# A change to a kernel

A Trainium2 kernel in raw Bass. Each change is traced through the code before it is run; then its result is given, and at the end why.

## The inputs

From the reference program:

~~~python
D_MODEL = 2048
BATCH = 1
SEQ = 256
DEPTH = 1
CHUNK = 64
Q_BLOCK = 128
ROPE_THETA = 10000.0
EPS = 1e-6
MIX_WIDTH = D_MODEL
HEAD_DIM = 128
A_WIDTH = MIX_WIDTH // 2
B_WIDTH = MIX_WIDTH - A_WIDTH
A_HEADS = A_WIDTH // HEAD_DIM
B_HEADS = B_WIDTH // HEAD_DIM
IDX_HEADS = 16
IDX_DIM = 64
TOPK_MAX = 256
SPLITS = (A_WIDTH, A_WIDTH, A_WIDTH, A_WIDTH, IDX_HEADS * IDX_DIM, IDX_DIM, IDX_HEADS,
          B_WIDTH, B_WIDTH, B_WIDTH, B_WIDTH)
N_IN = sum(SPLITS)
GRID_W = 64
N_Q_HEADS = 8
N_KV_HEADS = 2
Q_PER_KV = N_Q_HEADS // N_KV_HEADS
ATTN_W = N_Q_HEADS * HEAD_DIM
KV_W = N_KV_HEADS * HEAD_DIM
HYENA_W = D_MODEL - ATTN_W
HYENA_GROUPS = 8
HYENA_ORDER = 2
SHORT_TAPS = 3
FILTER_EMB = 33
FILTER_HIDDEN = 64
DECAY_TARGET = 1e-2
FAST_DECAY_PCT = 0.3
SLOW_DECAY_PCT = 1.5
IN_W = (HYENA_ORDER + 1) * HYENA_W + ATTN_W + 2 * KV_W + 2 * D_MODEL
D_FF = -(-8 * D_MODEL // (3 * 256)) * 256
_drawn_inputs = setup_inputs
def setup_inputs(seed=0):
    out = dict(first_inputs(seed))
    for name, value in second_inputs(seed + 1).items():
        if name != "x":
            out[name + "_2"] = value
    return out
def setup_inputs(seed=0):
    import zlib
    import numpy as np
    out = dict(_drawn_inputs(seed))
    spreads = {}
    factors = {'ada_b': 3.035,
     'norm_g': 7.099,
     'q_norm_g': 8.0,
     'k_norm_g': 8.0,
     'idx_k_norm_g': 8.0,
     'hgrn_lb_logits': 8.0,
     'hgrn_norm_g': 26.101,
     'b_gate_2': 64.0,
     'hy_conv_b_2': 51.432,
     'flt_b1_2': 64.0,
     'flt_b2_2': 64.0,
     'flt_b3_2': 64.0,
     'flt_freq_2': 64.0,
     'q_norm_g_2': 46.018,
     'k_norm_g_2': 37.933,
     'mix_norm_g_2': 3.631,
     'flt_w1_2': 8.0,
     'flt_w2_2': 8.0,
     'flt_w3_2': 8.0,
     'flt_w4_2': 8.0,
     'ffn_norm_g_2': 8.0}
    for name, (base, spread) in spreads.items():
        noise = np.random.default_rng([zlib.crc32(name.encode()), seed]).standard_normal(out[name].shape)
        drawn = base * np.exp(spread * noise) if base else spread * noise
        out[name] = jnp.asarray(drawn.astype(out[name].dtype))
    for name, factor in factors.items():
        out[name] = (out[name] * factor).astype(out[name].dtype)
    return out
~~~

## The kernel

This version passes the check below. Parts that the changes do not touch are left out, as marked.

~~~python
import math
from contextlib import ExitStack
import numpy as np
import concourse.bass as bass
from concourse import mybir
from concourse.alu_op_type import AluOpType as ALU
F32 = mybir.dt.float32
F32R = mybir.dt.float32r
I32 = mybir.dt.int32
ACT = mybir.ActivationFunctionType
AX = mybir.AxisListType
P = 128
SEQ = 256
TT = SEQ // P
D = 2048
KT = D // P
# ... lines 17 to 21 left out
IDX_H, IDX_D = 16, 64
# ... lines 23 to 29 left out
HY = 1024
# ... lines 31 to 58 left out
C_NORM, C_MIX, C_FFN, C_CW, C_CB, C_HB, C_AB = 0, KT, 2 * KT, 3 * KT, P, P + 24, P + 32
# ... lines 60 to 75 left out
LEAD = 3
STREAMS = ("v", "x1", "x0")
# ... lines 78 to 83 left out
STREAM_AT = ((10, 12, 18, 20), (26, 28, 34, 36), (42, 44, 50, 52))
# ... lines 85 to 111 left out
    def part(self, j, n=0):
# ... lines 113 to 118 left out
    def step(self, part, share=1e9):
# ... lines 120 to 132 left out
def build(nc, a, out):
    Gemm.chunks = Gemm.groups_before = 0
    ctx = ExitStack()
    with ctx:
# ... lines 137 to 151 left out
        cols = sb("cols", [P, 2 * P])
# ... lines 153 to 174 left out
        xtmp = sb("xtmp", [P, 4, SEQ])
# ... lines 176 to 235 left out
        lb, lb_tmp = proj[:, :, I_Q:I_Q + A_W], xtmp[:].rearrange("p a n -> p (a n)")
# ... lines 237 to 250 left out
        sn_filter = xtmp[:].rearrange("p a n -> p (a n)")[:, 0:5 * P].rearrange("p (a n) -> p a n", a=5)
# ... lines 252 to 255 left out
        proj2 = sb("proj2", [P, TT, N_IN2], F32, st)
# ... lines 257 to 268 left out
        decay = proj2[:, :, B_G:B_G + HY]
        kc_f, ks_f = (proj2[:, :, B_G + (2 + q) * HY:B_G + (3 + q) * HY] for q in range(2))
        z_tok = proj2[:, :, 0:HY]
        x0T = [proj2[:, c // 4, HY + (c % 4) * SEQ:HY + (c % 4) * SEQ + SEQ] for c in range(8)]
        q2T, k2T, v2 = (proj2[:, :, c:] for c in (B_Q, B_K, B_V))
        w4 = gate
        dft_t = gate[:, 0:2 * TT * SEQ].rearrange("p (a t n) -> p a t n", a=2, t=TT)
        merged = proj2[:, :, 0:D]
        y_t = [proj2[:, c // 4, D + (c % 4) * SEQ:D + (c % 4) * SEQ + SEQ] for c in range(8)]
# ... lines 278 to 292 left out
        v_chain, a_chain = sem("v_chain"), sem("a_chain")
# ... lines 294 to 309 left out
        def later(parts):
            return [p + LEAD for p in parts]
# ... lines 312 to 352 left out
        def multiply_group(pe, gm, j, stat, before=None, beside=None):
# ... lines 354 to 357 left out
            for n in range(gm.parts):
# ... lines 359 to 364 left out
                for i in range(HT):
                    k = HT * n + i
                    x_hi, x_lo = stat(k, j)
                    for t in range(TT):
                        tok = slice(t * P, t * P + P)
                        for q, (l, r) in enumerate(((x_hi, hi), (x_hi, lo), (x_lo, hi))):
# ... lines 371 to 375 left out
        def multiply(pe, gm, stat, before=None, beside=None):
# ... lines 377 to 379 left out
        used = {"v": sem("used_v"), "a": sem("used_a")}
        units, count = {}, {"v": 0, "a": 0}
        order = []
        seen = {"v": 0, "a": 0}
        def bank(pe, key, reader):
            u = len(order)
            if u >= len(pm):
                r, n = order[u - len(pm)]
                pe.wait_ge(used[r], n)
            count[reader] += 1
            order.append((reader, count[reader]))
            assert key not in units, key
            units[key] = (u, reader, count[reader])
            return pm[u % len(pm)]
        def content(eng, key, reader=None):
            u, r, n = units[key]
            if reader is not None:
                assert r == reader and seen[r] == n - 1, (key, r, n, seen)
                seen[r] = n
            eng.wait_ge(filled, u + 1)
            return pm[u % len(pm)]
        signals = {}
        def sig(name):
            if name not in signals:
                signals[name] = sem(name)
            return signals[name]
# ... lines 406 to 427 left out
        def _(pe):
            def mm(o, l, r, start=True, stop=True, **kw):
                return nc.tensor.matmul(o, l, r, start=start, stop=stop, **kw)
            def drained(key):
                _, r, n = units[key]
                pe.wait_ge(used[r], n)
            def turn_unit(name, src, u):
                b = bank(pe, (name, u), "v")
                for k in (2 * u, 2 * u + 1):
                    for t in range(TT):
                        i = nc.tensor.transpose(b[:, ((k % 2) * TT + t) * P:((k % 2) * TT + t + 1) * P],
                                                src[:, t, k * P:k * P + P], ident[:])
                i.then_inc(filled, 1)
            def turn_rows(name, src, k_tiles):
                for u in range(k_tiles // 2):
                    turn_unit(name, src, u)
            def turning(parts):
                todo = [(name, src, u) for name, src, k_tiles in parts for u in range(k_tiles // 2)]
# ... lines 446 to 481 left out
            def turn_heads_unit(name, src, u, reader):
                b = bank(pe, (name, u), reader)
                for h in (2 * u, 2 * u + 1):
                    for t in range(TT):
                        o = ((h % 2) * TT + t) * P
                        i = nc.tensor.transpose(b[:, o:o + P], src[:, t, h * HD:h * HD + HD], ident[:])
                i.then_inc(filled, 1)
            def recurrence():
# ... lines 490 to 497 left out
                for q, (n, t) in enumerate(((0, 0), (0, 1), (1, 0), (1, 1))):
# ... lines 499 to 511 left out
            def turn_scaled(n):
                for x, (name, src) in enumerate((("qa", qa), ("ka", ka), ("qb", proj[:, :, R_Q:R_Q + A_W]))):
                    for u in (2 * n, 2 * n + 1):
                        yield TURN_AT[n] + x
                        pe.wait_ge(sig("scaled"), 8 * (n + 1))
                        turn_heads_unit(name, src, u, "a")
# ... lines 518 to 573 left out
            def attend_beside():
                for x, (name, c0) in enumerate((("q", A_Q), ("k", A_K))):
# ... lines 576 to 609 left out
            def block_one():
# ... lines 611 to 613 left out
                for u, p in enumerate(MIX_PARTS):
# ... lines 615 to 617 left out
            def rows_turned(name, src, at, ready):
                for u, p in enumerate(at):
                    yield p
                    ready(u)
                    turn_unit(name, src, u)
# ... lines 623 to 629 left out
            def i2(p):
                return g_i2.part(0) + p
            def filter_spectrum():
                for n in range(2):
                    yield i2(LAYER_AT[n])
                    pe.wait_ge(sig(f"sin{n + 1}"), 1)
                    mm(bank(pe, ("layer", n), "v")[:, 0:P], w23[:, n], h3T[:]).then_inc(filled, 1)
                for i in range(4 * TT):
                    yield i2(TAPS_AT + i // 2)
# ... lines 639 to 644 left out
                yield i2(NORM_AT)
# ... lines 646 to 651 left out
                for i in range(8):
                    yield i2(SPEC_AT + i)
# ... lines 654 to 662 left out
            def hyena():
                for x, name in enumerate(STREAMS):
                    for u, p in enumerate(STREAM_AT[x]):
                        yield i2(p)
                        evacuated(pe, g_i2, 2 * x + u // 2)
                        turn_unit(name, proj2[:, :, PLACE_I2[2 * x]:], u)
                for t in range(TT):
                    yield i2(Z_AT + t)
                    pe.wait_ge(sig("z_ready"), 1)
                    for u in range(2):
                        b = bank(pe, ("z", t, u), "a")
                        for c in range(4):
                            m = nc.tensor.transpose(b[:, c * P:c * P + P], y_t[4 * u + c][:, t * P:t * P + P], ident[:])
                        m.then_inc(filled, 1)
                for i in range(8):
                    yield i2(ZSPEC_AT + i)
# ... lines 679 to 685 left out
                for c in range(8):
                    yield i2(CONV_AT + c)
# ... lines 688 to 692 left out
                    for j, src in ((0, kc_f), (1, ks_f)):
                        for m_ in range(TT):
                            m = mm(b[:, 0:SEQ], src[:, m_, c * P:c * P + P], dft_t[:, j, m_], start=(q == 0), stop=(q == 3))
                            q += 1
                    m.then_inc(filled, 1)
            def attend_second():
                for u in range(NH // 2 + 1):
                    yield i2(QK2_AT + u // 2 if u < NH // 2 else QK2_AT + 3)
# ... lines 701 to 710 left out
                for i in range(n + 6):
                    yield i2(AT2_AT + i)
# ... lines 713 to 732 left out
                for u in range(NH // 2):
                    yield i2(YA_AT + u)
# ... lines 735 to 765 left out
            pe.sem_inc(sig("act_used"), 2)
# ... lines 767 to 780 left out
        def _(dve):
            v = nc.vector
            links = [0]
            def link(ins):
                links[0] += 1
                ins.then_inc(v_chain, 1)
                dve.wait_ge(v_chain, links[0])
            def drained(key):
                _, r, n = units[key]
                dve.wait_ge(used[r], n)
            def turned_by(key):
                dve.wait_ge(filled, units[key][0] + 1)
# ... lines 793 to 826 left out
            def halves_of(name, k_tiles, k0, scale=None, shift=None):
                def lows_of(u):
                    for k in (2 * u, 2 * u + 1):
                        dve.wait_ge(sig("x_hi"), turned[0] + k + 1)
                        i = v.tensor_tensor(h_lo[:, k0 + k], xtmp[:, k % 4], h_hi[:, k0 + k].bitcast(F32), ALU.subtract)
                        i.then_inc(*((used["v"], 1) if k % 2 else (sig("lo_step"), 1)))
# ... lines 833 to 835 left out
                for u in range(n + 1):
                    if u < n:
                        b = content(dve, (name, u))
                        for k in (2 * u, 2 * u + 1):
# ... lines 840 to 842 left out
                            src = b[:, (k % 2) * SEQ:(k % 2) * SEQ + SEQ]
                            if scale is None:
                                i = v.tensor_copy(xtmp[:, k % 4], src)
                            elif shift is None:
                                i = v.tensor_scalar(xtmp[:, k % 4], src, scale(k), None, ALU.mult)
                            else:
                                i = v.tensor_scalar(xtmp[:, k % 4], src, scale(k), shift(k), ALU.mult, ALU.add)
                            i.then_inc(sig("x_tmp"), 1)
                    if u >= 1:
                        content(dve, (name, u - 1), "v")
# ... lines 853 to 857 left out
            def tile_lows(name, at, k0=0, scale=None):
                base = tiles[0]
                tiles[0] += len(at)
                for u, p in enumerate(at):
                    yield p
                    b = content(dve, (name, u), "v")
                    dve.wait_ge(sig("tile_hi"), base + u + 1)
                    k = k0 + 2 * u
                    if scale is None:
                        i = v.tensor_tensor(h_lo[:, k:k + 2], b[:, :].rearrange("p (k n) -> p k n", k=2),
                                            h_hi[:, k:k + 2].bitcast(F32), ALU.subtract)
                    else:
                        for q in range(2):
                            i = v.scalar_tensor_tensor(h_lo[:, k + q], b[:, q * SEQ:q * SEQ + SEQ], scale(2 * u + q),
                                                       h_hi[:, k + q].bitcast(F32), ALU.mult, ALU.subtract)
                    i.then_inc(used["v"], 1)
# ... lines 874 to 902 left out
            def normalise(name):
# ... lines 904 to 910 left out
                dve.sem_inc(sig(name + "_rows"), 1)
            def head_scale(name, src, n, d):
                m = hs[:, 0:2, 0:n]
                dve.wait_ge(sig(name + "_sq"), 1)
                link(v.tensor_reduce(m, src.rearrange("p t (h d) -> p t h d", d=d), AX.X, ALU.add))
# ... lines 916 to 919 left out
            flat_tmp = xtmp[:].rearrange("p a n -> p (a n)")
# ... lines 921 to 961 left out
            dve.sem_inc(gate_used, 2)
            dve.wait_ge(sig("rows_clear"), 3)
            v.tensor_copy(cols[:, 0:P], content(dve, "ra", "v")[:, 0:P]).then_inc(used["v"], 1)
            v.tensor_copy(cols[:, P:2 * P], content(dve, "rb", "v")[:, 0:P]).then_inc(used["v"], 1)
            v.tensor_copy(w1T[:, 0, 0:EMB], content(dve, "w1", "v")[:, 0:EMB]).then_inc(used["v"], 1)
# ... lines 967 to 972 left out
            dve.sem_inc(sig("w1_split"), 1)
# ... lines 974 to 1032 left out
            link(v.tensor_tensor(mod_cols[:], mod_bank[:, 0:2 * KT], cols[:, C_AB:C_AB + 2 * KT], ALU.add))
            link(v.scalar_tensor_tensor(g_col[:], mod_cols[:, KT:2 * KT], 1.0, cols[:, C_NORM:C_NORM + KT], ALU.add, ALU.mult))
# ... lines 1035 to 1053 left out
            def recurrence():
# ... lines 1055 to 1061 left out
                yield D_AT[0] + LEAD
# ... lines 1063 to 1066 left out
                for m, (n, t) in enumerate(((0, 0), (0, 1), (1, 0), (1, 1))):
                    yield D_AT[m] + 2 * LEAD
# ... lines 1069 to 1072 left out
                    for q, (o, x) in enumerate(((qa[:, t, c], qc), (ka[:, t, c], kc[:, t, c]), (qc, qc), (kc[:, t, c], kc[:, t, c]))):
# ... lines 1074 to 1077 left out
                for h in range(NH + 1):
                    if h < NH:
                        yield HEAD_AT + 2 * h + LEAD
                        b = content(dve, ("ds", h, 0), "v")
                        b1 = content(dve, ("ds", h, 1))
# ... lines 1083 to 1088 left out
                        i.then_inc(used["v"], 1)
                        drained(("ds", h, 0))
                        content(dve, ("ds", h, 1), "v")
                        dve.sem_inc(used["v"], 1)
                        dve.sem_inc(sig("state_ready"), 1)
                        b = content(dve, ("aT", h), "v")
# ... lines 1095 to 1098 left out
                        i.then_inc(used["v"], 1)
                        drained(("aT", h))
                        dve.sem_inc(sig("a_ready"), 1)
                    if h >= 1:
                        yield HEAD_AT + 2 * h + 1 + LEAD
                        b = content(dve, ("oT", h - 1), "v")
                        v.tensor_copy(heads(proj, R_Q)[:, :, h - 1], b[:, 0:TT * HD].rearrange("p (t d) -> p t d", d=HD))\
                         .then_inc(used["v"], 1)
                drained(("oT", NH - 1))
                dve.sem_inc(sig("or_ready"), 1)
                for t in range(TT):
                    yield OUT_AT + LEAD - 1 + t
# ... lines 1111 to 1113 left out
                yield OUT_AT + LEAD + 3
# ... lines 1115 to 1117 left out
                for t in range(TT):
                    for h in range(NH):
# ... lines 1120 to 1123 left out
                        if h % 4 == 3:
                            yield OUT_AT + LEAD + 4 + 2 * t + h // 4
                dve.wait_ge(v_chain, links[0])
            def index():
                n = 0
                for t in range(TT):
                    nk = P * (t + 1)
                    if t == 0:
                        yield INDEX_AT[1] + LEAD
                        dve.wait_ge(sig("adm_in"), 16)
                    for j in range(IDX_H // 2):
                        yield INDEX_AT[1 + t] + j + LEAD
# ... lines 1136 to 1148 left out
                    for r in range(TOPK // 8):
                        if r % 2 == 0:
                            yield INDEX_AT[1 + t] + IDX_H // 2 + LEAD + r // 2
                        link(v.max(top8[:, t], w))
                        link(v.match_replace(w, top8[:, t], w, REPLACED))
                    yield INDEX_AT[1 + t] + IDX_H // 2 + LEAD + TOPK // 16
# ... lines 1155 to 1157 left out
                for j in range(ADA_GATE):
                    yield INDEX_AT[2] + IDX_H // 2 + 2 + j // 2 + LEAD
                    v.tensor_copy(gate[:, j * GW:j * GW + GW], content(dve, ("gate", j), "v")[:, :]).then_inc(used["v"], 1)
                    yield 0.7
            def attend_beside():
                n = len(AT_STEPS)
                for i in range(n + 6):
                    yield AT_AT + i + LEAD
                    if i < n:
                        t, h = AT_STEPS[i]
                        nk = at_keys(i)
                        b = content(dve, ("at1", "s", i), "v")
# ... lines 1170 to 1172 left out
                        v.scalar_tensor_tensor(s, b[:, 0:nk], hs[:, t, h:h + 1], sel_add[:, t, 0:nk], ALU.mult, ALU.add)\
                         .then_inc(used["v"], 1)
                        drained(("at1", "s", i))
                        v.tensor_reduce(nm[:, i:i + 1], s, AX.X, ALU.max, negate=True).then_inc(sig("at1_scores"), 1)
                    if i >= 6:
                        x = i - 6
                        t, h = AT_STEPS[x]
                        b = content(dve, ("at1", "o", x), "v")
# ... lines 1181 to 1183 left out
                        v.scalar_tensor_tensor(heads(proj, A_Q)[:, t, h], b[:, 0:HD], rs[:, x:x + 1],
                                               heads(proj, A_G)[:, t, h], ALU.mult, ALU.mult).then_inc(used["v"], 1)
                        if x in (n // 2 - 1, n - 1):
                            drained(("at1", "o", x))
                            dve.sem_inc(sig("mix_a"), 1)
# ... lines 1189 to 1192 left out
            def turn_tables():
                for w in range(2):
                    g = gains[:, w].unsqueeze(1).to_broadcast([P, TT, HD]).rearrange("p t (a h) -> p t a h", a=2)
                    for q, x in enumerate((cos_q, sin_q)):
# ... lines 1197 to 1202 left out
            def rotate_gained(x, w, t):
                n = x.shape[-2]
                t1, t2 = (flat_tmp[:, q * GW:q * GW + n * HD].rearrange("p (n a h) -> p n a h", n=n, a=2) for q in range(2))
                for q, o in enumerate((t1, t2)):
# ... lines 1207 to 1215 left out
            def queries_and_keys():
# ... lines 1217 to 1226 left out
                yield HEAD_AT + 2 * NH + 1 + LEAD + 1
                for r in range(2):
                    link(v.tensor_copy(rp1[:, :, r * IDX_D:r * IDX_D + IDX_D], ki[:, :, 0]))
                dve.sem_inc(sig("ki_roped"), 1)
# ... lines 1231 to 1237 left out
                dve.sem_inc(sig("qi_roped"), 1)
                yield from turn_tables()
                for x, (c0, j0) in enumerate(((A_Q, IN_Q), (A_K, IN_K))):
# ... lines 1241 to 1250 left out
                    if x == 0:
                        link(v.tensor_scalar(m, m, HD ** -0.5, None, ALU.mult))
                        dve.sem_inc(sig("qk_roped"), 1)
                    else:
                        dve.sem_inc(sig("k_turned"), 1)
            def block_one():
# ... lines 1257 to 1259 left out
                yield g_in.part(IN_RG + 1, LEAD)
# ... lines 1261 to 1272 left out
            def residual(gm, name, gated):
                def step(j):
# ... lines 1275 to 1277 left out
                    if gated:
# ... lines 1279 to 1281 left out
                        dve.sem_inc(sig(name + "_added"), 1)
# ... lines 1283 to 1285 left out
            def hidden_layer(n):
                if n:
                    v.tensor_scalar(h3T[:], content(dve, ("layer", n - 1), "v")[:, 0:P], f_cols[:, n:n + 1], None, ALU.add)\
                     .then_inc(used["v"], 1)
                    drained(("layer", n - 1))
                else:
                    link(v.tensor_scalar(h3T[:], h3T[:], f_cols[:, n:n + 1], None, ALU.add))
                link(v.tensor_scalar(h3T[:], h3T[:], f_cols[:, 3:4], None, ALU.mult))
                yield 0.8
                def last(i):
                    i.then_inc(sig(f"sin{n + 1}"), 1)
                    dve.wait_ge(sig(f"sin{n + 1}"), 1)
                yield from sine(sn_filter, h3T[:], h3T[:], P, 0, last)
            def i2(p):
                return g_i2.part(0) + p
            def filter_taps():
                yield i2(SINE_AT[0])
                dve.wait_ge(sig("f_cols_in"), 16 * 8)
                dve.wait_ge(sig("z_used"), EMB // FK)
                yield from hidden_layer(0)
                for n in range(1, 3):
                    yield i2(SINE_AT[n])
                    yield from hidden_layer(n)
                dve.wait_ge(sig("decay_in"), 16)
                for i in range(4 * TT):
                    yield i2(TAPS_AT + i // 2 + LEAD)
                    t, n = i // 4, i % 4
                    b = content(dve, ("taps", t, n), "v")
                    o = (n % 2) * GW
                    v.tensor_tensor((hf if n < 2 else hb)[:, t, o:o + GW], b[:, :], decay[:, t, o:o + GW], ALU.mult)\
                     .then_inc(used["v"], 1)
                drained(("taps", 1, 3))
                yield i2(ABS_AT)
                link(v.memset(hb[0:1, 0], 0.0))
                w4v = w4[:].rearrange("p (t n) -> p t n", t=TT)
                for t in range(TT):
                    v.scalar_tensor_tensor(w4v[:, t], hf[:, t], -1.0, hf[:, t], ALU.mult, ALU.max).then_inc(v_chain, 1)
                    links[0] += 1
                    yield i2(ABS_AT + 3 * t + 1)
                    link(v.scalar_tensor_tensor(decay[:, t], hb[:, t], -1.0, hb[:, t], ALU.mult, ALU.max))
                    yield i2(ABS_AT + 3 * t + 2)
                    link(v.tensor_tensor(decay[:, t], decay[:, t], w4v[:, t], ALU.add))
                    yield i2(ABS_AT + 3 * t + 3)
                dve.sem_inc(sig("abs_ready"), 1)
                for t in range(TT):
                    link(v.tensor_tensor(w4v[:, t], hf[:, t], hb[:, t], ALU.subtract))
                    yield i2(ABS_AT + 2 * t + 7)
                    link(v.tensor_tensor(hf[:, t], hf[:, t], hb[:, t], ALU.add))
                    yield i2(ABS_AT + 2 * t + 8)
                    link(v.tensor_copy(hb[:, t], w4v[:, t]))
                dve.sem_inc(sig("taps_ready"), 1)
                yield i2(NORM_AT + LEAD)
                b = content(dve, "norm", "v")
                link(v.tensor_scalar(hn[:], b[:, 0:8], float(SEQ), None, ALU.mult))
                v.reciprocal(hn[:], hn[:]).then_inc(used["v"], 1)
                drained("norm")
            def hyena():
                for x, name in enumerate(STREAMS):
                    part = 2 - x
                    for u, p in enumerate(STREAM_AT[x]):
                        yield i2(p + LEAD)
                        b = content(dve, (name, u), "v")
                        for q in range(2):
# ... lines 1349 to 1359 stand in the diff
                                i.then_inc(used["v"], 1)
                                drained((name, u))
                            else:
# ... lines 1363 to 1368 stand in the diff
                    yield i2(ZSPEC_AT + 2 * i + 1 + LEAD)
                    n, m_ = i // 2, i % 2
                    o = slice(n * GW, n * GW + GW)
                    bc = content(dve, ("zspec", n, m_, 0), "v")
                    if i == 0:
                        dve.wait_ge(used["a"], units[("spec", 1, 1, 1)][2])
                    re, im = kc_f[:, m_, o], ks_f[:, m_, o]
                    bs = content(dve, ("zspec", n, m_, 1), "v")
                    link(v.tensor_tensor(flat_tmp[:, 0:GW], bc[:, :], im, ALU.mult))
                    link(v.tensor_tensor(flat_tmp[:, GW:2 * GW], bs[:, :], re, ALU.mult))
                    v.tensor_tensor(re, bc[:, :], re, ALU.mult).then_inc(used["v"], 1)
                    v.tensor_tensor(im, bs[:, :], im, ALU.mult).then_inc(used["v"], 1)
                    drained(("zspec", n, m_, 1))
                    link(v.tensor_tensor(re, re, im, ALU.subtract))
                    link(v.tensor_tensor(im, flat_tmp[:, 0:GW], flat_tmp[:, GW:2 * GW], ALU.add))
                    dve.sem_inc(sig("y_spec"), 1)
                for c in range(8):
                    yield i2(CONV_AT + c + LEAD)
                    b = content(dve, ("conv", c), "v")
                    link(v.tensor_scalar(y_t[c], y_t[c], cols[:, C_HB + c:C_HB + c + 1], None, ALU.mult))
                    v.scalar_tensor_tensor(y_t[c], b[:, 0:SEQ], hn[:, c:c + 1], y_t[c], ALU.mult, ALU.add)\
                     .then_inc(used["v"], 1)
                    drained(("conv", c))
                    link(v.tensor_tensor(y_t[c], y_t[c], x0T[c], ALU.mult))
                dve.sem_inc(sig("y_ready"), 1)
                for u in range(4):
                    yield i2(Y_AT + u)
                    dve.wait_ge(sig("y_hi"), u + 1)
                    y = proj2[:, u // 2, D + (u % 2) * 2 * SEQ:D + (u % 2) * 2 * SEQ + 2 * SEQ].rearrange("p (k n) -> p k n", k=2)
                    v.tensor_tensor(h_lo[:, 2 * u:2 * u + 2], y, h_hi[:, 2 * u:2 * u + 2].bitcast(F32), ALU.subtract)\
                     .then_inc(sig("y_lo"), 1)
            def rotate_second(x, w, t):
                n = x.shape[-2]
                t1, t2 = (flat_tmp[:, q * GW:q * GW + n * HD].rearrange("p (n d) -> p n d", n=n) for q in range(2))
                def quarters(y):
                    return y.rearrange("p (b a h) -> p b a h", b=2, a=2)
                for q in range(2):
                    v.tensor_tensor(quarters(turns2[:, q]), quarters(gains2[:, w]), ax[:, q, t].rearrange("p (b h) -> p b h", b=2)
                                    .unsqueeze(2).to_broadcast([P, 2, 2, HD // 4]), ALU.mult).then_inc(v_chain, 1)
                    links[0] += 1
                dve.wait_ge(v_chain, links[0])
                for q, o in enumerate((t1, t2)):
                    v.tensor_tensor(o, x, turns2[:, q].unsqueeze(1).to_broadcast([P, n, HD]), ALU.mult).then_inc(v_chain, 1)
                    links[0] += 1
                dve.wait_ge(v_chain, links[0])
                a1, a2, ax_ = (y.rearrange("p n (b a h) -> p (n b) a h", b=2, a=2) for y in (t1, t2, x))
                v.tensor_tensor(ax_[:, :, 0], a1[:, :, 0], a2[:, :, 1], ALU.subtract).then_inc(v_chain, 1)
                links[0] += 1
                link(v.tensor_tensor(ax_[:, :, 1], a1[:, :, 1], a2[:, :, 0], ALU.add))
            def rotations():
                yield i2(ROTATE_AT)
                dve.wait_ge(sig("ax_in"), 48)
                dve.wait_ge(sig("qk2_sq"), 1)
                q = hs[:, :, 0:NH]
                v.tensor_scalar(q, q, 1.0 / HD, EPS, ALU.mult, ALU.add).then_inc(sig("qk2_ms"), 1)
                for t in range(TT):
                    for h in range(0, NH, 4):
                        rotate_second(heads(proj2, B_Q)[:, t, h:h + 4], 0, t)
# ... lines 1427 to 1430 left out
                dve.sem_inc(sig("qk2_roped"), 1)
                yield i2(ROTATE_AT + 11)
# ... lines 1433 to 1435 left out
                for t in range(TT):
                    rotate_second(heads(proj2, B_K, 2)[:, t], 1, t)
# ... lines 1438 to 1440 left out
                for t in range(TT):
                    for h in range(2):
                        x = heads(proj2, B_K, 2)[:, t, h]
# ... lines 1444 to 1446 left out
                dve.sem_inc(sig("qk2_roped"), 1)
            def attend_second():
                n = TT * NH
                for i in range(n + 6):
                    yield i2(AT2_AT + i + LEAD)
                    if i < n:
                        t, h = i // NH, i % NH
                        b = content(dve, ("at2", "s", i), "v")
# ... lines 1455 to 1457 left out
                        v.tensor_scalar(x, b[:, 0:SEQ], hs[:, t, h:h + 1], None, ALU.mult).then_inc(used["v"], 1)
                        drained(("at2", "s", i))
                        v.tensor_reduce(nm[:, i:i + 1], x, AX.X, ALU.max, negate=True).then_inc(sig("at2_scores"), 1)
                    if i >= 6:
                        x = i - 6
                        t, h = x // NH, x % NH
                        b = content(dve, ("at2", "o", x), "v")
                        dve.wait_ge(sig("at2_weights"), x + 1)
                        link(v.reciprocal(rs[:, x:x + 1], rs[:, x:x + 1]))
                        v.tensor_scalar(heads(proj2, B_Q)[:, t, h], b[:, 0:HD], rs[:, x:x + 1], None, ALU.mult)\
                         .then_inc(used["v"], 1)
                drained(("at2", "o", n - 1))
                dve.sem_inc(sig("o2_rows"), 1)
                yield from tile_lows("ya", [i2(YA_AT + u + LEAD) for u in range(NH // 2)], 8)
# ... lines 1472 to 1475 left out
            def second_rows():
                yield from tile_lows("h2", later(H2_PARTS), 0, lambda k: cols[:, C_MIX + k:C_MIX + k + 1])
# ... lines 1478 to 1484 left out
            def gates(j):
# ... lines 1486 to 1490 left out
                for t in range(TT):
                    i = v.scalar_tensor_tensor(proj2[:, t, PLACE_I2[j]:PLACE_I2[j] + GW], pair[:, t], rr[:, 0, t:t + 1],
# ... lines 1493 to 1501 left out
            def branches(j):
# ... lines 1503 to 1506 left out
                mg, gt = merged[:, :, o], proj2[:, :, B_G + D * (j % 2):B_G + D * (j % 2) + D][:, :, o]
                if j % 2:
# ... lines 1509 to 1511 left out
                    dve.sem_inc(sig("merged_rows"), 1)
# ... lines 1513 to 1516 left out
            def last_rows():
                yield from tile_lows("mg", later(MG_PARTS))
                yield from tile_lows("h3", later(H3_PARTS), 0, lambda k: cols[:, C_FFN + k:C_FFN + k + 1])
# ... lines 1520 to 1532 left out
            def activate(g):
# ... lines 1534 to 1545 left out
                dve.sem_inc(sig("act_ready"), 1)
# ... lines 1547 to 1565 left out
        def _(act):
            s = nc.scalar
            links = [0]
            def link(ins):
                links[0] += 1
                ins.then_inc(a_chain, 1)
                act.wait_ge(a_chain, links[0])
            def turned_by(key):
                act.wait_ge(filled, units[key][0] + 1)
            def squares(name, j):
                for t in range(TT):
                    if j or t:
                        act.wait_ge(sig(name + "_sq"), TT * j + t)
                    s.activation(xtmp[:, 0:2].rearrange("p a n -> p (a n)"), x_res[:, t, j * GW:j * GW + GW], ACT.Square,
# ... lines 1580 to 1583 left out
            def tile_highs(name, at, k0=0, scale=None):
                for u, p in enumerate(at):
                    yield p
                    b = content(act, (name, u))
                    k = k0 + 2 * u
                    if scale is None:
                        i = s.activation(h_hi[:, k:k + 2], b[:, :].rearrange("p (k n) -> p k n", k=2), ACT.Copy)
                    else:
                        for q in range(2):
                            i = s.activation(h_hi[:, k + q], b[:, q * SEQ:q * SEQ + SEQ], ACT.Copy, scale=scale(2 * u + q))
                    i.then_inc(sig("tile_hi"), 1)
            turned = [0]
            def highs(k_tiles, k0):
                for k in range(k_tiles):
                    act.wait_ge(sig("x_tmp"), turned[0] + 1)
                    s.activation(h_hi[:, k0 + k], xtmp[:, (k0 + k) % 4], ACT.Copy).then_inc(sig("x_hi"), 1)
                    turned[0] += 1
            def first_group(gm, units=KT // HT):
# ... lines 1602 to 1604 left out
                for n in range(-ahead, gm.parts):
                    if n + ahead < units:
# ... lines 1607 to 1642 left out
            act.sem_inc(sig("mod_read"), 2)
# ... lines 1644 to 1648 left out
            for q, name in enumerate(("flt_b1_2", "flt_b2_2", "flt_b3_2", "flt_freq_2")):
# ... lines 1650 to 1655 left out
            for q, name in enumerate(("flt_w2_2", "flt_w3_2")):
# ... lines 1657 to 1673 left out
            for q, name in enumerate(("q_norm_g", "k_norm_g", "idx_k_norm_g", "hgrn_norm_g")):
                w = IDX_D if q == 2 else HD
                act.dma_start(gains[:, q, 0:w], a[name][0].partition_broadcast(P)).then_inc(sig("gains_in"), 16)
            def roots(name, columns):
                act.wait_ge(sig(name + "_ms"), 1)
                for i, m in enumerate(columns):
                    s.activation(m, m, ACT.Sqrt).then_inc(sig(name + "_root"), 1)
            def read_in(j):
# ... lines 1682 to 1688 left out
                if j == IN_RQ - 1:
                    for q in range(2):
                        evacuated(act, g_in, IN_F + q)
                    act.sem_inc(sig("rf_sig"), 1)
            def recurrence():
# ... lines 1694 to 1697 left out
                yield D_AT[0] - 1 + LEAD
                b = content(act, "dec", "a")
                s.activation(dec[:].rearrange("p h c -> p (h c)"), b[:, 0:4 * NH], ACT.Exp).then_inc(used["a"], 1)
                for m, (n, t) in enumerate(((0, 0), (0, 1), (1, 0), (1, 1))):
                    if m == 3:
                        yield from heads_turned(0)
                    yield D_AT[m] + LEAD
                    if m:
                        act.wait_ge(sig("scaled"), 4 * m)
                    b = content(act, ("D", t, n, 0), "a")
                    s.activation(decays[0], b[:, :], ACT.Exp).then_inc(sig("decays"), 1)
                    s.activation(decays[1], b[:, :], ACT.Exp, scale=-1.0).then_inc(used["a"], 1)
                    for j in (1, 2):
                        yield D_AT[m] + j + LEAD
                        b = content(act, ("D", t, n, j), "a")
                        s.activation(decays[j + 1], b[:, :], ACT.Exp).then_inc(used["a"], 1)
                    act.wait_ge(used["a"], units[("D", t, n, 2)][2])
                    act.sem_inc(sig("decays"), 3)
# ... lines 1716 to 1722 left out
                yield OUT_AT + LEAD + 2
                act.wait_ge(sig("or_ms"), 1)
                s.activation(ho[:], ho[:], ACT.Sqrt).then_inc(sig("or_root"), 1)
            def head_unit(name, dst, u):
                b = content(act, (name, u), "a")
                s.activation(dst[:, 2 * u:2 * u + 2].rearrange("p h n -> p (h n)"), b[:, :], ACT.Copy).then_inc(used["a"], 1)
            def heads_turned(n):
                for x, (name, dst) in enumerate((("qa", qaT), ("ka", kaT), ("qb", qbT))):
                    for u in (2 * n, 2 * n + 1):
                        yield TURN_AT[n] + x + LEAD
                        head_unit(name, dst, u)
            def index():
                for u in range(IDX_H // 4):
                    yield INDEX_AT[0] + u // 2 + LEAD
                    head_unit("qi", qiT, u)
                yield INDEX_AT[0] + 2 + LEAD
                b = content(act, ("ki", 0), "a")
                s.activation(kiT[:], b[:, 0:SEQ], ACT.Copy).then_inc(used["a"], 1)
                n = 0
                for t in range(TT):
                    nk = P * (t + 1)
                    for j in range(IDX_H // 2):
                        yield INDEX_AT[1 + t] + j + LEAD
                        b = content(act, ("ix", t, j), "a")
                        if n >= 2:
                            act.wait_ge(sig("relu_used"), n - 1)
                        s.activation(sc_r[:, 2 * (n % 2):2 * (n % 2) + 2, 0:nk],
                                     b[:, :].rearrange("p (r n) -> p r n", r=2)[:, :, 0:nk], ACT.Relu,
                                     scale=IDX_D ** -0.5).then_inc(used["a"], 1)
                        act.wait_ge(used["a"], units[("ix", t, j)][2])
                        act.sem_inc(sig("relu_done"), 1)
                        n += 1
            def attend_beside():
                for x, (name, dst) in enumerate((("q", qT1), ("k", kT1))):
                    for u in range(NH // 2):
                        yield QK_AT + 3 * x + u // 2 + LEAD
                        head_unit(name, dst, u)
                n = len(AT_STEPS)
                for i in range(n + 2):
                    yield AT_AT + i + LEAD + 1
                    if i < n:
# ... lines 1764 to 1766 left out
                        s.activation(sc_p1[:, i % 4, 0:at_keys(i)], sc_s1[:, i % 4, 0:at_keys(i)], ACT.Exp,
                                     bias=nm[:, i:i + 1], accum_out=rs[:, i:i + 1]).then_inc(sig("at1_weights"), 1)
                    if i >= 2:
                        x = i - 2
                        b = content(act, ("at1", "w", x), "a")
                        if x >= 4:
                            turned_by(("at1", "o", x - 4))
                        s.activation(sc_pT1[:, x % 4].rearrange("p c n -> p (c n)")[:, 0:at_keys(x)], b[:, 0:at_keys(x)],
                                     ACT.Copy).then_inc(used["a"], 1)
            def norms():
                yield g_in.part(IN_S + 2, 1)
                roots("ki", (hn[:, 0:TT],))
                for x, (c0, j0) in enumerate(((A_Q, IN_Q), (A_K, IN_K))):
# ... lines 1780 to 1788 left out
                    act.sem_inc(sig("qk_sq"), 1)
                    yield g_in.part(j0 + 2, 7)
                    act.wait_ge(sig("qk_ms"), x + 1)
                    m = hs[:, :, NH * x:NH * x + NH]
                    s.activation(m, m, ACT.Sqrt).then_inc(sig("qk_root"), 1)
                yield K_SCALED_AT
                act.wait_ge(sig("k_turned"), 1)
                for h in range(NH):
                    for t in range(TT):
                        k = heads(proj, A_K)[:, t, h]
                        i = s.activation(k, k, ACT.Copy, scale=hs[:, t, NH + h:NH + h + 1])
                        i.then_inc(a_chain, 1)
                        links[0] += 1
                    if h % 2:
                        yield K_SCALED_AT + (h + 1) // 2
                act.wait_ge(a_chain, links[0])
                act.sem_inc(sig("qk_roped"), 1)
            def block_one():
                yield from recurrence()
                yield from index()
                yield from attend_beside()
                yield from tile_highs("mix", later(MIX_PARTS))
                yield from tile_highs("h2", later(H2_PARTS), 0, lambda k: cols[:, C_MIX + k:C_MIX + k + 1])
                yield g_i2.part(0, 6)
                root("h2", rr[:, 0])
            def gate_loads():
                ada_v = a["ada_w"][0].rearrange("(p k) n -> p k n", k=KT)
                for i in range(ADA_GATE * RING):
                    yield GATE_AT[0] - LEAD if i < 2 else GATE_AT[i - 2] + 4
                    g, c = i // RING, i % RING
                    act.wait_ge(gate_used, i + 1)
                    act.dma_start(gate_raw[i % 2], ada_v[:, CK * c:CK * c + CK, 2 * D + g * GW:2 * D + g * GW + GW])\
                       .then_inc(gate_landed[i % 2], 16)
            chain, norm_work, gate_work = Spare(block_one()), Spare(norms()), Spare(gate_loads())
            beside = ((chain, 1e9), (norm_work, 1.2), (gate_work, 1e9))
            groups(g_in, range(1, g_in.groups), read_in, None, beside)
            assert norm_work.over and gate_work.over
            squares_h2 = squares_of("h2", lambda j: act.wait_ge(sig("h2_added"), j + 1))
            groups(g_o, range(g_o.groups), lambda j: read_in(g_in.groups - 1) if j < 0 else None, squares_h2, ((chain, 1e9),))
            act.dma_start(ax[:], a["axial"]).then_inc(sig("ax_in"), 16)
            act.dma_start(gains2[:, 0], a["q_norm_g_2"][0].partition_broadcast(P)).then_inc(sig("ax_in"), 16)
            act.dma_start(gains2[:, 1], a["k_norm_g_2"][0].partition_broadcast(P)).then_inc(sig("ax_in"), 16)
            def sigmoid_of(j):
                evacuated(act, g_i2, j)
                g = proj2[:, :, PLACE_I2[j]:PLACE_I2[j] + GW]
                s.activation(g, g, ACT.Sigmoid).then_inc(sig("bg_sig"), 1)
            def out_i2(j):
                pair = multiplied(act, g_i2, j)
                if j == 0:
                    act.wait_ge(sig("h2_scale"), 1)
                for t in range(TT):
                    i = s.activation(proj2[:, t, PLACE_I2[j]:PLACE_I2[j] + GW], pair[:, t], ACT.Copy, scale=rr[:, 0, t:t + 1])
                    if t == 0:
                        i.then_inc(a_chain, 1)
                        links[0] += 1
                i.then_inc(evac[pair_of(g_i2, j)], 1)
            def i2(p):
                return g_i2.part(0) + p
# ... lines 1847 to 1852 stand in the diff
                if j > I2_G:
                    sigmoid_of(j - 1)
            def filter_spectrum():
                yield i2(HRING + 8)
                act.dma_start(decay, a["decay"].rearrange("(t p) n -> p t n", p=P)).then_inc(sig("decay_in"), 16)
                act.dma_start(dft[:], a["dft"]).then_inc(sig("dft_in"), 16)
                for t in range(TT):
                    act.dma_start(w4[t * HID:t * HID + HID, :], a["flt_w4_2"][0]).then_inc(sig("w4_in"), 16)
                for i in range(8):
                    yield i2(SPEC_AT + i + LEAD)
                    n, m_, j = i // 4, i // 2 % 2, i % 2
                    b = content(act, ("spec", n, m_, j), "a")
                    o = slice(n * GW, n * GW + GW)
                    s.activation((kc_f, ks_f)[j][:, m_, o], b[:, :], ACT.Copy).then_inc(used["a"], 1)
                    if i == 0:
# ... lines 1868 to 1873 stand in the diff
                        b = content(act, ("z", t, u), "a")
                        turned_by(("x0", 3))
                        s.activation(z_tok[:, t, u * GW:u * GW + GW], b[:, :], ACT.Copy).then_inc(used["a"], 1)
                for u in range(4):
                    yield i2(Y_AT + u)
                    act.wait_ge(sig("y_ready"), 1)
                    y = proj2[:, u // 2, D + (u % 2) * 2 * SEQ:D + (u % 2) * 2 * SEQ + 2 * SEQ].rearrange("p (k n) -> p k n", k=2)
                    s.activation(h_hi[:, 2 * u:2 * u + 2], y, ACT.Copy).then_inc(sig("y_hi"), 1)
            def squares_second():
                for x, (c0, n, j0, j1) in enumerate(((B_Q, NH, I2_Q, I2_Q + 1), (B_K, 2, I2_KV, I2_KV))):
                    for h in range(n):
                        if h % 4 == 0:
                            yield g_i2.part(j0 + h // 4 + 1, HRING - 1)
                            evacuated(act, g_i2, j0 + h // 4)
                        for t in range(TT):
                            i = s.activation(sq_junk2[:], heads(proj2, c0, n)[:, t, h], ACT.Square,
                                             accum_out=hs[:, t, NH * x + h:NH * x + h + 1])
                            link(i)
                        yield 0.9
                    act.sem_inc(sig("qk2_sq"), 1)
                    yield i2(ROTATE_AT + 2 if x == 0 else ROTATE_AT + 12)
                    act.wait_ge(sig("qk2_ms"), x + 1)
                    m = hs[:, :, NH * x:NH * x + n]
                    s.activation(m, m, ACT.Sqrt).then_inc(sig("qk2_root"), 1)
            def attend_second():
                for u in range(NH // 2 + 1):
                    yield i2((QK2_AT + u // 2 if u < NH // 2 else QK2_AT + 3) + LEAD)
                    b = content(act, ("q2", u) if u < NH // 2 else ("k2", 0), "a")
                    dst = q2T[:, :, 2 * HD * u:2 * HD * u + 2 * HD] if u < NH // 2 else k2T[:, :, 0:2 * HD]
                    for t in range(TT):
                        i = s.activation(dst[:, t].rearrange("p (h n) -> p h n", h=2),
                                         b[:, :].rearrange("p (h t n) -> p t h n", h=2, t=TT)[:, t], ACT.Copy)
                        if t == 0:
                            i.then_inc(a_chain, 1)
                            links[0] += 1
                    i.then_inc(used["a"], 1)
                n = TT * NH
                for i in range(n + 2):
                    yield i2(AT2_AT + i + LEAD + 1)
                    if i < n:
                        act.wait_ge(sig("at2_scores"), i + 1)
                        if i >= 4:
                            turned_by(("at2", "w", i - 4))
                        s.activation(sc_p[:, i % 4], sc_s[:, i % 4], ACT.Exp,
                                     bias=nm[:, i:i + 1], accum_out=rs[:, i:i + 1]).then_inc(sig("at2_weights"), 1)
                    if i >= 2:
                        x = i - 2
                        b = content(act, ("at2", "w", x), "a")
                        if x >= 4:
                            turned_by(("at2", "o", x - 4))
                        s.activation(sc_pT[:, x % 4].rearrange("p c n -> p (c n)"), b[:, 0:SEQ], ACT.Copy).then_inc(used["a"], 1)
                yield from tile_highs("ya", [i2(YA_AT + u + LEAD) for u in range(NH // 2)], 8)
            groups(g_i2, (0,), None, lambda j: squares_h2(g_o.groups), ((chain, 1e9),))
            assert chain.over
            attention = Spare(attend_second())
            groups(g_i2, range(1, g_i2.groups), read_i2, beside_i2,
                   ((Spare(filter_spectrum()), 1e9), (Spare(hyena()), 1e9), (attention, 1e9), (Spare(squares_second()), 1.2)))
            def block_two():
                yield from tile_highs("mg", later(MG_PARTS))
                yield from tile_highs("h3", later(H3_PARTS), 0, lambda k: cols[:, C_FFN + k:C_FFN + k + 1])
# ... lines 1934 to 1945 left out
            for g in range(n_ff):
                groups(g_f, (2 * g,), None, None if g else lambda j: squares_h3(g_o2.groups), () if g else ((chain, 1e9),))
                for n in range(g_f.parts):
                    high(act, g_f, 2 * g + 1, n)
                    if n == HRING - 1:
# ... lines 1951 to 1955 left out
                        for t in range(TT):
                            i = s.activation(act_t[:, act_slot(g), t], pair[:, t], ACT.Silu, scale=rr[:, 1, t:t + 1])
# ... lines 1958 to 1967 left out
        def _(sp):
# ... lines 1969 to 1975 left out
            def beside_in(j):
                if j == g_in.groups - 1:
                    sp.wait_ge(filled, units[("at1", "s", len(AT_STEPS) - 1)][0] + 1)
# ... lines 1979 to 2000 left out
        def _(pool):
# ... lines 2002 to 2006 left out
            def filter_sum(e):
# ... lines 2008 to 2027 left out
                pool.sem_inc(sig("z_used"), 1)
# ... lines 2029 to 2118 left out
~~~

## The check

Each version is built for the chip and then run in the instruction-level simulator with its race detector on. The run must end, and the outputs must be finite and agree with the reference within bounds. A version can fail by a data race, a semaphore race, a deadlock, NaN or inf, wrong values, a read of memory that it has not written, or a refusal by the build. The simulator fills memory that was never written with NaN and refuses most reads of bytes that still belong to an earlier tile.

## Change 1, to the kernel above

~~~diff
--- before.py
+++ after.py
@@ -1349,11 +1349,12 @@
                             c = 2 * u + q
                             f = part * 8 + c
                             src = b[:, q * SEQ:q * SEQ + SEQ]
-                            o = {2: y_t[c], 1: xtmp[:, 3], 0: x0T[c]}[part]
+                            o = {2: y_t[c], 1: proj2[:, 1, SEQ * q:SEQ * q + SEQ], 0: x0T[c]}[part]
                             def tap(j):
                                 w = C_CW + 24 * j + f
                                 return cols[:, w:w + 1]
-                            link(v.tensor_scalar(o, src, tap(1), cols[:, C_CB + f:C_CB + f + 1], ALU.mult, ALU.add))
+                            if q == 0:
+                                dve.wait_ge(sig("middle_taps"), 4 * x + u + 1)
                             link(v.scalar_tensor_tensor(o[:, 1:SEQ], src[:, 0:SEQ - 1], tap(0), o[:, 1:SEQ], ALU.mult, ALU.add))
                             i = v.scalar_tensor_tensor(o[:, 0:SEQ - 1], src[:, 1:SEQ], tap(2), o[:, 0:SEQ - 1], ALU.mult, ALU.add)
                             if q:
@@ -1363,6 +1364,8 @@
                                 link(i)
                             if part == 1:
                                 link(v.tensor_tensor(y_t[c], y_t[c], o, ALU.mult))
+                                if q:
+                                    dve.sem_inc(sig("z_made"), 1)
                     if part == 1:
                         dve.sem_inc(sig("z_ready"), 1)
                 for i in range(4):
@@ -1847,6 +1850,7 @@
             def read_i2(j):
                 if j == I2_X0:
                     turned_by(("v", 3))
+                    act.wait_ge(sig("z_ready"), 1)
                 if j < I2_G:
                     out_i2(j)
             def beside_i2(j):
@@ -1868,6 +1872,20 @@
                         act.wait_ge(sig("taps_ready"), 1)
                         act.dma_start(dft_t, a["dft_t"]).then_inc(sig("dft_t_in"), 16)
             def hyena():
+                for x, name in enumerate(STREAMS):
+                    part = 2 - x
+                    for u, p in enumerate(STREAM_AT[x]):
+                        yield i2(p + LEAD)
+                        b = content(act, (name, u))
+                        if part == 1 and u:
+                            act.wait_ge(sig("z_made"), u)
+                        for q in range(2):
+                            c = 2 * u + q
+                            f = part * 8 + c
+                            o = {2: y_t[c], 1: proj2[:, 1, SEQ * q:SEQ * q + SEQ], 0: x0T[c]}[part]
+                            i = s.activation(o, b[:, q * SEQ:q * SEQ + SEQ], ACT.Identity, bias=cols[:, C_CB + f:C_CB + f + 1],
+                                             scale=cols[:, C_CW + 24 + f:C_CW + 25 + f])
+                        i.then_inc(sig("middle_taps"), 1)
                 for t in range(TT):
                     yield i2(Z_AT + t + LEAD)
                     for u in range(2):
~~~

### Trace

1. Hunks in order.
   - DVE `hyena`, part 1: the target moves from `xtmp[:, 3]` to `proj2[:, 1, SEQ*q:SEQ*q+SEQ]` (columns 0..511 of token tile 1). The middle-tap `tensor_scalar` and its `link` go. A wait on `middle_taps` at `4*x+u+1` is added when q is 0.
   - DVE, part 1: `z_made` rises by one after q = 1.
   - ACT `read_i2(I2_X0)`: adds a wait on `z_ready` at 1.
   - ACT `hyena`: 12 units of two `Identity` activations, PSUM bank to `o`, with `cols` as scale and bias. It waits on `filled` and `z_made`, and increments `middle_taps`.

2. Do the arithmetic and indices agree? The old tap was `w = C_CW + 24*1 + f`, and the new scale is `cols[:, C_CW+24+f:C_CW+25+f]`, the same column. The bias `C_CB + f` is unchanged. C_CW = 48, so the scale spans columns 72..95; the bias spans 128..151, inside 256. ScalarE computes func(scale*in+bias), and the Trainium skill's ScalarE page allows [128,1] pointers for both and lists identity at a 1 ULP budget, with identity as filler in every table set. ACT may read PSUM and write SBUF, and all data is 4-byte. The values agree.

3. Are `cols` written before ACT reads them? DVE copies `"ra"` and `"rb"` there, each with `used["v"]`. PE waits on later `used["v"]` counts when banks are reused, long before `("v",0)`, and ACT waits on `filled` for that unit. `tile_highs("h2", ...)` also reads `cols` on ACT before this. Ordered.

4. Does the `middle_taps` count agree? ACT increments once per unit, on the q = 1 instruction. First unit x=0,u=0: count 1, DVE waits 1. Middle x=1,u=2: count 7, DVE waits 4+2+1 = 7. Last x=2,u=3: 12 and 12. One engine increments it, with monotone waits, so no foreign increment can meet them.

5. Is the q = 0 activation covered by an increment on q = 1? ACT is strict FIFO by the skill, and an attached increment fires on completion. `tile_highs` with a scale is built alike: two activations, one `tile_hi`, after which DVE reads both halves. The second instruction therefore carries the first, and DVE's in-place `scalar_tensor_tensor` on `o` starts after both writes.

6. Can ACT and DVE collide on one PSUM bank? Both read the bank of `(name, u)`. DVE's first read now follows the `middle_taps` wait, after both ACT reads. For unit u+1 ACT may read while DVE still reads unit u, but these are distinct successive units in `pm[u % len(pm)]`. PE reuses a bank after `used["v"]`, incremented by DVE's q = 1 instruction, itself after ACT's reads. `content(act, key)` has no reader, so the `seen` assertion is not touched. Closed.

7. Removed `link`: the first outer tap is still linked. The last is linked (q=0) or drained through `used["v"]` (q=1) before the `y_t` multiply. `o` comes from ACT under the wait. For q = 1 no second wait is needed, because the unit's increment covers both halves. No DVE dependency is lost.

8. Is the temporary free? Part 1 writes halves q = 0 and 1, 512 columns. Unit u = 1 waits `z_made >= 1`, raised after unit 0's q = 1 multiply was linked; unit 3 waits 3. The link chain retires the q = 0 multiply too. Reuse is ordered.

9. Whose bytes lie in columns 0..511 of tile 1? `PLACE_I2` is left out. The printed waits place the streams: `z_tok` (0..1023) waits `turned_by(("x0", 3))`, so raw x0 lies there, and raw x0 waits `turned_by(("v", 3))`, so raw v lies there earlier. Raw x1 there as well would leave `x0T` (1024..2047) without a previous owner and would need a different wait before x0. It fits 1024..2047, which `x0T` takes after x1 is turned. ACT's first temporary write waits on `filled` for `("x1",0)`, which PE issues after all four v units. PE's reads are done.

10. Could raw x0 overwrite the temporary while DVE reads it? `out_i2(I2_X0)` now stands behind `z_ready`, raised after the last x1 multiply is linked. Group I2_X0+1 follows on the same queue. Closed by `act.wait_ge(sig("z_ready"), 1)`.

11. Does that wait hang ACT? `z_ready` needs ACT's own taps for `("x1",3)`, yielded at 36+3 = 39. `STREAM_AT` steps by 8 parts per group, so group 4 (I2_X0) occupies parts 32..39. A group is evacuated in the next one: `squares_second` expects it at `part(j0+1, HRING-1)`, and `read_in(g_in.groups-1)` is called in the following GEMM. The wait hence stands at part 40 or later, after ACT's taps at 39. DVE's x1 work at 39 needs highs only up to there. `groups` and `Spare` bodies are left out. DVE's `hyena` has no fractional yield, unlike the share-metered `hidden_layer`, so nothing printed makes it lag past 40.

12. Other cycles: at part 13, ACT waits for PE's turn at 10, and DVE waits for ACT at 13. PE at 10 needs halves of parts around 10, already issued. At 31, ACT waits `z_made >= 1`, which DVE raises at 29 after ACT's taps at 29. At 37 and 39 the same lag repeats. ACT's `taps_ready` wait follows a `spec` unit; nothing printed makes `taps_ready` depend on a later ACT tap. No ring closes.

13. Are `y_t` and `x0T` safe for ACT to write? `y_t` (2048..3071) was first written by DVE at the same place, behind the same `filled` wait ACT now takes. For `x0T`, the former raw x1 was read by PE before `("x0",0)` was filled. PE's z transposes wait `z_ready`, and `x0T` is next read in the convolution, on DVE after its own taps. Closed.

14. Semaphores: two new names. Whether the total stays under the 256 on the core, of which some are reserved, cannot be formed from the printed lines; growth is small. No new SBUF is taken.

15. Weighing: no certain fault stands. The riskiest new access is ACT writing columns 0..511 of `proj2` tile 1 while raw x0 is due there, closed by the `z_ready` wait. What remains is that wait's position relative to part 39, which depends on the omitted `groups`; the printed positions put it after. The forecast is a pass.

Verdict before the run: it passes the check (chance of passing: 80 in 100).

### Result

The version passed the check. It also gave the right result on a Trainium2 chip.

## Why change 1 passed

A near version failed with a data race:

~~~text
RaceCondition: Single-core race (core 0)
WRITE(xtmp) without proper synchronization with prior op READ(xtmp) which is DVE instruction #809, but this WRITE is only synchronized with DVE instructions through #808.
Prior Instruction I-11995 : DVE TensorTensor wait:S[used_v]>=101 out=[dt.float32@proj2_set+2304:[[17408, 128], [1, 256]]] in=[dt.float32@proj2_set+2304:[[17408, 128], [1, 256]], dt.float32@xtmp_set+768:[[1024, 128], [1, 256]]] op=AluOpType.mult  update:S[v_chain]++1
[cut]
~~~

From that version to this one:

~~~diff
--- before.py
+++ after.py
@@ -1350,5 +1350,5 @@
                             f = part * 8 + c
                             src = b[:, q * SEQ:q * SEQ + SEQ]
-                            o = {2: y_t[c], 1: xtmp[:, 2 + q], 0: x0T[c]}[part]
+                            o = {2: y_t[c], 1: proj2[:, 1, SEQ * q:SEQ * q + SEQ], 0: x0T[c]}[part]
                             def tap(j):
                                 w = C_CW + 24 * j + f
@@ -1365,4 +1365,6 @@
                             if part == 1:
                                 link(v.tensor_tensor(y_t[c], y_t[c], o, ALU.mult))
+                                if q:
+                                    dve.sem_inc(sig("z_made"), 1)
                     if part == 1:
                         dve.sem_inc(sig("z_ready"), 1)
@@ -1849,4 +1851,5 @@
                 if j == I2_X0:
                     turned_by(("v", 3))
+                    act.wait_ge(sig("z_ready"), 1)
                 if j < I2_G:
                     out_i2(j)
@@ -1876,9 +1879,9 @@
                         b = content(act, (name, u))
                         if part == 1 and u:
-                            act.wait_ge(used["v"], units[(name, u - 1)][2])
+                            act.wait_ge(sig("z_made"), u)
                         for q in range(2):
                             c = 2 * u + q
                             f = part * 8 + c
-                            o = {2: y_t[c], 1: xtmp[:, 2 + q], 0: x0T[c]}[part]
+                            o = {2: y_t[c], 1: proj2[:, 1, SEQ * q:SEQ * q + SEQ], 0: x0T[c]}[part]
                             i = s.activation(o, b[:, q * SEQ:q * SEQ + SEQ], ACT.Identity, bias=cols[:, C_CB + f:C_CB + f + 1],
                                              scale=cols[:, C_CW + 24 + f:C_CW + 25 + f])
~~~

The easiest place to break is the reuse of the part 1 temporary. ACT now writes the next unit's middle tap into the same 256 columns that DVE reads for the unit before in `y_t[c] * o`.

The near version guarded that write with `act.wait_ge(used["v"], units[(name, u - 1)][2])`. DVE raises `used["v"]` on the last outer tap, before the multiply, so the wait shows the bank is free, not the temporary. The message fits. Prior op #809 is a DVE `mult` reading `xtmp_set+768`, which is `xtmp[:, 3]`, and writing `proj2_set+2304`, which is `y_t[1]`: unit 0, q = 1. The write is ordered only through #808, likely that outer tap. The message does not name the writer; likely it is ACT's unit 1, q = 1 activation.

Here `z_made` rises after `link(v.tensor_tensor(y_t[c], y_t[c], o, ALU.mult))`, whose `v_chain` wait retires the multiply, and ACT waits `act.wait_ge(sig("z_made"), u)`. The rule is from the code: a wait orders only what finished before its increment.

The temporary also moved into `proj2` columns where raw x0 is due, likely from `z_tok`'s wait. `act.wait_ge(sig("z_ready"), 1)` holds `out_i2` until all four units are multiplied. Moving it with the old wait would leave the same race (not run).

The trace in hindsight. The forecast was right. Step 8 decided it: unit 1 waits `z_made` at 1 and unit 3 at 3, each raised after the linked q = 1 multiply, exactly what the near version lacked. Step 10 closed the new risk from the move. Step 15 ranked that second place as the riskiest; the near run points to step 8's.

Recounted: `middle_taps` 1, 7 and 12; columns 72..95 and 128..151; `y_t` 2048..3071; parts 29, 31, 37 and 39.

Steps 9 and 11 rested on left-out lines, `PLACE_I2` and the bodies of `groups` and `Spare`. Step 5 leaned partly on the likeness to `tile_highs`. Step 14 had no semaphore total. The run settles these doubts for this build: no deadlock, no race, no refusal.

To carry over. When a producer moves to another engine and reuses a temporary, check that its wait counts the last reader of the temporary, not an earlier increment that only frees the PSUM bank. If the temporary also moves into a shared buffer, find the wait that holds back that buffer's next writer.
